# A change to a kernel

A Trainium2 kernel in raw Bass. Each change is traced through the code before it is run; then its result is given, and at the end why.

## The inputs

From the reference program:

~~~python
D_MODEL = 1024
BATCH = 1
SEQ = 512
DEPTH = 1
DEC_BATCH = 8
DEC_SEQ = 4
PAST_LEN = 4096
PAGE_SIZE = 128
HEAD_DIM = 64
NSA_HEADS = 8
NSA_KV_GROUPS = 2
NSA_REP = NSA_HEADS // NSA_KV_GROUPS
NSA_N_BRANCH = 3
CMP_BLOCK = 32
CMP_STRIDE = 16
CMP_SPAN = CMP_BLOCK // CMP_STRIDE
CMP_HIDDEN = 128
SEL_BLOCK = 64
N_SEL = 16
NSA_WINDOW = 512
BLOCKS_PER_PAGE = PAGE_SIZE // SEL_BLOCK
DIL_CONFIGS = ((128, 1), (512, 4), (2048, 16))
N_DIL_GROUPS = 3
DIL_HEADS = 8
SGU_CHUNK = 128
SGU_GROUPS = 8
SGU_WIDTH = SGU_GROUPS * HEAD_DIM
D_FF = 4 * D_MODEL
N_BRANCHES = 3
NSA_Q_W = NSA_HEADS * HEAD_DIM
NSA_KV_W = NSA_KV_GROUPS * HEAD_DIM
DIL_W = DIL_HEADS * HEAD_DIM
COL_SPLITS = (NSA_Q_W, 2 * NSA_N_BRANCH * NSA_KV_W, NSA_N_BRANCH * NSA_HEADS, 3 * N_DIL_GROUPS * DIL_W, 2 * SGU_WIDTH, N_BRANCHES * D_MODEL)
D_IN = sum(COL_SPLITS)
SPLIT_POINTS = tuple(int(c) for c in np.cumsum(COL_SPLITS)[:-1])
BLOCK_Q = 128
SEL_Q_BLOCK = 32
FORCED_SCORE = 1e4
RMS_EPS = 1e-6
~~~

The reference program's inputs, by name, type and shape:

~~~text
x_prompt: float32 [1, 512, 1024]
x_sample: float32 [8, 4, 1024]
cache_cmp_kv: float32 [320, 1, 128, 2, 2, 64]
cache_sel_kv: float32 [320, 1, 128, 2, 2, 64]
cache_win_kv: float32 [8, 1, 512, 2, 2, 64]
cache_dil1_kv: float32 [8, 1, 128, 2, 8, 64]
cache_dil2_kv: float32 [8, 1, 512, 2, 8, 64]
cache_dil3_kv: float32 [8, 1, 2048, 2, 8, 64]
page_table: int32 [8, 32]
norm_mix_g: float32 [1, 1024]
w_in: float32 [1, 1024, 10008]
cmp_pe: float32 [1, 2, 32, 64]
cmp_w1: float32 [1, 2, 2048, 128]
cmp_b1: float32 [1, 2, 128]
cmp_w2: float32 [1, 2, 128, 64]
sgu_ln_g: float32 [1, 512]
sgu_ln_b: float32 [1, 512]
sgu_w: float32 [1, 8, 128, 128]
sgu_b: float32 [1, 8, 128]
w_branch_a: float32 [1, 512, 1024]
w_branch_b: float32 [1, 512, 1024]
w_branch_c: float32 [1, 512, 1024]
w_out: float32 [1, 1024, 1024]
norm_mlp_g: float32 [1, 1024]
w_up: float32 [1, 1024, 4096]
w_down: float32 [1, 4096, 1024]
norm_final_g: float32 [1024]
~~~

## The kernel

This version passes the check below. Parts that the changes do not touch are left out, as marked.

~~~python
from contextlib import ExitStack
import numpy as np
import concourse.bass as bass
from concourse import mybir
F32 = mybir.dt.float32
I32 = mybir.dt.int32
ALU = mybir.AluOpType
ACT = mybir.ActivationFunctionType
AX = mybir.AxisListType
P = 128
D = 1024
KD = D // P
SEQ = 512
B = 8
S = 4
# ... lines 16 to 18 left out
NI = SEQ // P
# ... lines 20 to 24 left out
R = 4
# ... lines 26 to 73 left out
    for at, d in ((C_MC, 1), (C_M4, 4), (C_M16, 16)):
# ... lines 75 to 85 left out
    at = np.arange(P)
# ... lines 87 to 135 left out
    at = 1304 + 4608
# ... lines 137 to 144 left out
    at = 1304 + 4608 + 1024
# ... lines 146 to 197 left out
        at = self.base + self.n
# ... lines 199 to 211 left out
def trunk(nc, t):
    ctx = ExitStack()
    with ctx:
# ... lines 215 to 232 left out
        names = ("const_landed g_landed sq_ready ss_ready std_ready h_ready w_used "
                 "dve_chain act_chain bulk_done out_done store_done".split())
        sm = {n: sem(n) for n in names}
# ... lines 236 to 288 left out
        att = sb("att", [P, 5904], pR)
# ... lines 290 to 305 left out
        gate_t = sb("gate_t", [24, NT], p1)
        uT = att[:, 0:4 * NT].rearrange("p (n q) -> p n q", n=4)
        vn = att[:, 4 * NT:4 * NT + (NI + 1) * 512].rearrange("p (i c) -> p i c", i=NI + 1)
        tmp = att[:, 5 * NT + 2560 - NT:5 * NT + 2560]
        tmp2 = att[:, 5 * NT + 2560:6 * NT + 2560]
        mean = sb("mean", [P, 1], p1)
        var = sb("var", [P, NI + 1], p1)
        ln_gb = sb("ln_gb", [P, 2, 512], p1)
        wsT = sb("wsT", [P, 8, P], p1)
        ws4 = sb("ws4", [NS, 8, NS], p1)
        bs = sb("bs", [P, 4, P + NS], p1)
        rcol = sb("rcol", [P, NI + 1], p1)
        s_t_read = sem("t_read")
        s_t_readS = sem("t_readS")
        s_tr_ready = sem("tr_ready")
        s_tr_read = sem("tr_read")
        s_gexp = sem("gate_tanh")
        s_gate = sem("gate_ready")
        s_uo = sem("u_ready")
        s_vz = sem("v_bank_ready")
        s_vz_read = sem("v_rows_scaled")
        s_gel0 = sem("v_rows_squared")
        s_xg = sem("input_weighted")
        s_rr = sem("deviations_turned")
        s_gel1 = sem("gelu_square")
        s_gel2 = sem("gelu_inner")
        s_gel3 = sem("gelu_tanh")
        s_ln = sem("ln_centred")
        s_lnv = sem("ln_squares_summed")
        s_std = sem("ln_deviation")
        s_v_ready = sem("v_ready")
        s_ws = sem("spatial_weights_ready")
        s_mix = sem("mixed_ready")
        s_rows = sem("gate_rows_landed")
        s_scr = sem("scratch_written")
        s_sgl = sem("sgu_landed")
        s_cw = sem("cmp_weights_landed")
        s_stat = sem("rows_written")
        def squares_pe(pe, k):
            pe.wait_ge(sm["sq_ready"], k + 1)
            for hf in range(2):
                last = pe.matmul(banks[hf][:, 0:HT], ones, sq(k)[:, HT * hf:HT * hf + HT],
                                 start=(k == 0), stop=(k == KD - 1))
            if k == KD - 1:
                last.then_inc(sm["ss_ready"], 1)
        ROWS = (NI,) + tuple(range(NI))
        def rows_of(i):
            return P if i < NI else NS
        def v_bank(i):
            return banks[4 + i] if i < NI else banks[3]
        def v_product(pe, i, k):
            m = rows_of(i)
            return pe.matmul(v_bank(i)[0:m, :], xT[:, k, i * P:i * P + m],
                             ring_slot(wr, U_V + k // 2)[:, (k % 2) * 512:(k % 2) * 512 + 512],
                             start=(k == 0), stop=(k == KD - 1))
        def t_tile(pe, wr, u, n, turn=0, per=0, m=P):
            unit_landed(pe, u, turn, per)
            w = ring_slot(wr, u)
            for k in range(KD):
                pe.matmul(banks[n % 2][0:m, 0:HT], w[:, k * P:k * P + m], hT[:, k, 0:HT],
                          start=(k == 0), stop=(k == KD - 1))
            for k in range(KD):
                last = pe.matmul(banks[2 + n % 2][0:m, 0:HT], w[:, k * P:k * P + m],
                                 hT[:, k, HT:NT], start=(k == 0), stop=(k == KD - 1))
            return last
# ... lines 371 to 377 stand in the diff
        s_xl = [sem("even_keys_landed"), sem("even_values_landed"), sem("odd_pages_landed")]
        s_x = sem("chunk_summed")
        def chunk_home(c):
            return cx_even[c % 2] if c // 2 % 2 == 0 else cx_odd[:, c % 2, :]
        def chunk_landed(eng, c):
            eng.wait_ge(s_xl[c % 2 if c // 2 % 2 == 0 else 2], 256 * (c // 4 + 1))
        def page_of(page, v):
            return t["cmp_pages"][bass.ds(page, 1), v, :, :].rearrange("o p n -> (o p) n")
        def load_even(sp, q, v):
            for i in range(16):
                if i % 8 == 0:
                    pages = page_numbers(mybir.EngineType.SP, q // 2 * PAGES + 16 * (q % 2) + i, 8)
                sp.dma_start(cx_even[v][:, P * i:P * i + P], page_of(pages[i % 8], v)
                             ).then_inc(s_xl[v], 16)
        def load_odd(sp, q):
            for i in range(16):
                if i % 8 == 0:
                    pages = page_numbers(mybir.EngineType.SP, q // 2 * PAGES + 16 * (q % 2) + i, 8)
                sp.dma_start(cx_odd[:, :, P * i:P * i + P],
                             t["cmp_pages"][bass.ds(pages[i % 8], 1), :, :, :].rearrange(
                                 "o v p n -> p (o v) n")).then_inc(s_xl[2], 16)
        with nc.Block() as block:
            @block.sync
            def _(sp):
                sp.dma_start(con[:, 0:C_HEAD], t["con"][:, 0:C_HEAD]).then_inc(sm["const_landed"], 16)
                sp.dma_start(norm_g[:, :, :], t["norm_g"]).then_inc(sm["const_landed"], 16)
                for k in range(KD):
                    sp.dma_start(xT[:, k, :], t["xT"][:, k, :]).then_inc(x_landed[k], 16)
                    if k in (0, 3):
                        load_units(sp, wr, k // 3, 1)
                load_units(sp, wr, 2, RING - 2)
                sp.dma_start(con[:, C_HEAD:C_M4], t["con"][:, C_HEAD:C_M4]).then_inc(s_sgl, 16)
                sp.dma_start(con[:, C_M1:], t["con"][:, C_M1:]).then_inc(s_sgl, 16)
                sp.dma_start(row[:, R_SGU:], t["row"][:, R_SGU:]).then_inc(s_sgl, 16)
                sp.dma_start(ln_gb[:, 0, :], t["ln_g"].to_broadcast([P, 512])
                             ).then_inc(s_sgl, 16)
                sp.dma_start(ln_gb[:, 1, :], t["ln_b"].to_broadcast([P, 512])
                             ).then_inc(s_sgl, 16)
                sp.dma_start(wsT[:, :, :], t["wsT"]).then_inc(s_sgl, 16)
                sp.dma_start(ws4[:, :, :], t["ws4"]).then_inc(s_sgl, 16)
                for hh in range(2):
                    sp.dma_start(bs[hh * DH:hh * DH + DH, :, :],
                                 t["bs"][hh:hh + 1].to_broadcast([DH, 4, P + NS])).then_inc(s_sgl, 16)
                sp.dma_start(pt[:, :], t["page_table"]).then_inc(s_sgl, 16)
                load_units(sp, wr, RING, U_DIL - RING)
                sp.dma_start(w1[:, :, :, :], t["w1"]).then_inc(s_cw, 16)
                sp.dma_start(w2[:, :, :], t["w2"]).then_inc(s_cw, 16)
                sp.dma_start(pe_t[:, :, :], t["pe_t"]).then_inc(s_cw, 16)
                sp.dma_start(b1[:, :], t["b1"]).then_inc(s_cw, 16)
                sp.wait_ge(s_ws, 1)
                sp.wait_ge(sm["w_used"], 16)
                load_even(sp, 0, 0)
                sp.wait_ge(s_t_read, 14)
                sp.wait_ge(s_t_readS, 10)
                sp.dma_start(t["kvT"], kvT[:, :, :]).then_inc(sm["out_done"], 16)
                sp.dma_start(t["kvS"], kvS[:, :, :]).then_inc(sm["out_done"], 16)
                load_even(sp, 0, 1)
                sp.wait_ge(s_v_ready, NI + 1)
                sp.dma_start(t["sgu_v"], vn[0:NS, NI, :]).then_inc(sm["out_done"], 16)
                sp.wait_ge(s_tr_read, 4)
                for g in range(G):
# ... lines 439 to 444 stand in the diff
                bulk_copies(pool, 4)
            @block.scalar
            def _(act):
                ch = Chain(act, sm["act_chain"])
                for k in range(KD):
                    act.wait_ge(x_landed[k], 16)
                    act.activation(sq(k), xT[:, k, :], ACT.Square).then_inc(sm["sq_ready"], 1)
                act.wait_ge(sm["const_landed"], 32)
                act.wait_ge(sm["ss_ready"], 1)
                for hf in range(2):
                    last = act.activation(rstd[:, HT * hf:HT * hf + HT], banks[hf][:, 0:HT], ACT.Sqrt,
                                          scale=1.0 / D, bias=con[:, C_EPS:C_EPS + 1])
                last.then_inc(sm["std_ready"], 1)
                def a_half(n):
                    act.wait_ge(sm["w_used"], n + 5)
                    dst = qaT[:, n, :] if n < 4 else kvT[:, n - 8, :]
                    act.activation(dst[:, 0:HT], banks[n % 2][:, 0:HT], ACT.Copy).then_inc(s_t_read, 1)
                for i, at in enumerate(ROWS):
                    m = rows_of(at)
                    act.wait_ge(s_vz_read, i + 1)
                    if i:
                        act.wait_ge(s_lnv, i)
                    act.activation(tmp[0:m, 0:512], vn[0:m, at, :], ACT.Square).then_inc(s_gel0, 1)
                    act.wait_ge(s_gel2, i + 1)
                    act.activation(tmp2[0:m, 0:512], tmp2[0:m, 0:512], ACT.Tanh,
                                   scale=GELU_C).then_inc(s_gel3, 1)
                    act.wait_ge(s_ln, i + 1)
                    act.activation(tmp[0:m, 0:512], vn[0:m, at, :], ACT.Square,
                                   accum_out=var[0:m, at:at + 1]).then_inc(s_lnv, 1)
                    if i >= 2:
                        a_half(i - 2)
                a_half(3)
                for n in range(4):
                    act.wait_ge(sm["w_used"], 9 + n)
                    if n:
                        act.wait_ge(s_uo, n)
                    else:
                        act.wait_ge(s_lnv, NI + 1)
                    bP, bS = banks[n % 2], banks[2 + n % 2]
                    act.activation(uT[:, n, 0:HT], bP[:, 0:HT], ACT.Copy)
                    act.activation(uT[:, n, HT:NT], bS[:, 0:HT], ACT.Copy)
                    act.activation(tmp[:, 0:HT], bP[:, 0:HT], ACT.Square)
                    act.activation(tmp[:, HT:NT], bS[:, 0:HT], ACT.Square).then_inc(s_t_read, 1)
                    act.wait_ge(s_gel2, 6 + n)
                    act.activation(tmp2[:, :], tmp2[:, :], ACT.Tanh, scale=GELU_C).then_inc(s_gel3, 1)
                act.activation(var[:, :], var[:, :], ACT.Sqrt, scale=1.0 / 512,
                               bias=con[:, C_EPS + 1:C_EPS + 2]).then_inc(s_std, 1)
                for n in range(8, 14):
                    a_half(n)
                act.wait_ge(sm["w_used"], 19)
                act.activation(gate_t[:, 0:HT], banks[0][0:24, 0:HT], ACT.Tanh, scale=0.5)
                act.activation(gate_t[:, HT:NT], banks[2][0:24, 0:HT], ACT.Tanh,
                               scale=0.5).then_inc(s_t_read, 1)
            @block.vector
            def _(dve):
                ch = dve_chain.on(dve)
                dve.wait_ge(sm["const_landed"], 32)
                ch.count(dve.memset(var[:, :], 1.0))
                for k in range(KD):
                    dve.wait_ge(sm["sq_ready"], k + 1)
                    dve.tensor_scalar(xT[:, k, :], xT[:, k, :], norm_g[:, 0, k:k + 1], None,
                                      ALU.mult).then_inc(s_xg, 1)
                dve.wait_ge(sm["std_ready"], 1)
                dve.reciprocal(rstd[:, :], rstd[:, :]).then_inc(s_stat, 1)
                dve.wait_ge(s_stat, 1)
# ... lines 510 to 699 left out
        s_sread = sem("scores_read")
# ... lines 701 to 703 left out
        s_tp = sem("group_ready")
# ... lines 705 to 712 left out
        hid = sb("hid", [HID, 2, 2, G, NSEG + 2], p2)
        hsq = att[:, 5376:5376 + G * NSEG].rearrange("p (g s) -> p g s", g=G)
        cx_diff = (sb("cx_diff", [P, UNIT], p2)[:, :],
                   cxp[:, :, :, :].rearrange("p v j n -> p (v j n)")[:, 0:UNIT])
        w_diff = (qkS[:, :, :, :].rearrange("p a b q -> p (a b q)")[:, 0:UNIT], con[:, C_M4:C_M4 + UNIT])
        s_wd = sem("weights_subtracted")
        s_xd = sem("segments_subtracted")
        s_xe = sem("chunk_first_half_read")
        s_xa = sem("chunk_joined")
        s_hs = sem("cmp_hidden_squared")
        s_hi = sem("cmp_hidden_inner")
        s_ht = sem("cmp_hidden_tanh")
        s_ho = sem("cmp_hidden_ready")
        def hidden_pe(pe, kv):
            if kv:
                pe.wait_ge(s_c2, 1)
            for hf in range(2):
                for jj in range(JJ):
                    last = pe.matmul(banks[4 + hf][:, 0:2 * SEGP + 2], w1[:, kv, 8 * hf + jj, :],
                                     cxp[:, kv, jj, :], start=(jj == 0), stop=(jj == JJ - 1))
            last.then_inc(s_hid, 1)
        def second_pe(pe):
            pe.wait_ge(s_c6, 2)
            for g in range(G):
                pe.matmul(banks[4][g * DH:g * DH + DH, 0:NC_P], w2[:, 0, :], hidp[:, 0, g, 0:NC_P],
                          start=True, stop=True)
            for g in range(G):
                last = pe.matmul(banks[5][0:NC_P, g * DH:g * DH + DH], hidp[:, 1, g, 0:NC_P],
                                 w2[:, 1, :], start=True, stop=True)
            last.then_inc(s_ck, 1)
        def bias_dve(dve, ch, kv):
            dve.wait_ge(s_hid, kv + 1)
            x = bias[:, kv:kv + 1]
            ch.link(dve.tensor_tensor(x, banks[4][:, 2 * SEGP:2 * SEGP + 1], b1[:, kv:kv + 1],
                                      ALU.add))
            dve.tensor_tensor(x, x, banks[5][:, 2 * SEGP + 1:2 * SEGP + 2],
                              ALU.add).then_inc(s_bias, 1)
        def hidden_act(act, kv):
            act.wait_ge(s_bias, kv + 1)
            act.activation(hidp[:, kv, :, :],
                           banks[4][:, 0:2 * SEGP].rearrange("p (g s) -> p g s", g=G),
                           ACT.Identity, bias=bias[:, kv:kv + 1]).then_inc(s_c1, 1)
            act.wait_ge(s_c2, kv + 1)
            act.activation(sqp[:, kv, :, 0:NC_P], hidp[:, kv, :, 0:NC_P], ACT.Square).then_inc(s_c3, 1)
        def tanh_act(act, kv):
            act.wait_ge(s_c4, kv + 1)
            x = sqp[:, kv, :, 0:NC_P]
            act.activation(x, x, ACT.Tanh, scale=GELU_C * GELU_A).then_inc(s_c5, 1)
        def join_dve(dve, kv):
            dve.wait_ge(s_c1, kv + 1)
            h = hidp[:, kv, :, 0:NC_P]
            dve.tensor_tensor(h, h, banks[5][:, 0:2 * SEGP].rearrange(
                "p (g s) -> p g s", g=G)[:, :, 1:SEGP], ALU.add).then_inc(s_c2, 1)
        def inner_dve(dve, kv):
            h, q = hidp[:, kv, :, 0:NC_P], sqp[:, kv, :, 0:NC_P]
            dve.wait_ge(s_c3, kv + 1)
            dve.scalar_tensor_tensor(out=q, in0=q, scalar=1.0 / GELU_A, in1=h, op0=ALU.add,
                                     op1=ALU.mult).then_inc(s_c4, 1)
        def outer_dve(dve, kv):
            h, q = hidp[:, kv, :, 0:NC_P], sqp[:, kv, :, 0:NC_P]
            dve.wait_ge(s_c5, kv + 1)
            dve.scalar_tensor_tensor(out=h, in0=q, scalar=1.0, in1=h, op0=ALU.add,
                                     op1=ALU.mult).then_inc(s_c6, 1)
        PAIRS = [(r, i) for i in range(NI - 1, -1, -1) for r in range(R)]
        def pair(n):
            r, i = PAIRS[n]
# ... lines 779 to 788 stand in the diff
            return FIRST_GROUP2[n] + projects(n, False) + {"flip": k, "sum": PAIRS[n][1] + 2}[kind]
        def group2_free_pe(pe, n):
            if n >= 2:
                pe.wait_ge(s_ptc, n - 1)
        def tiles2(n):
            return att[:, 2560 * (n % 2):2560 * (n % 2) + 2560].rearrange("p (h c) -> p h c", h=2)
        flat_b = obT[:, :, :].rearrange("p t q -> p (t q)")
        flipped = [flat_b[:, 0:1024], flat_b[:, 1024:2048]]
        flipped_c = [att[:, 5120:5248], att[:, 5248:5376]]
        class Parts:
            def __init__(self):
                self.n, self.left = 0, 3 * CHUNKS_FIRST
            def step(self):
                self.left = min(6, 3 * CHUNKS - self.n)
            def take(self, n=None):
                n = self.left if n is None else min(n, self.left)
                self.left -= n
                self.n += n
                return range(self.n - n, self.n)
        def diff_pool(pool, c):
            chunk_landed(pool, c)
            if c >= 2:
                pool.wait_ge(s_x, c - 1)
            elif c == 1:
                pool.wait_ge(s_hid, 2)
            x = chunk_home(c).rearrange("p (a e n) -> p a e n", a=16, e=2)
            pool.tensor_tensor(cx_diff[c % 2].rearrange("p (a n) -> p a n", a=16),
                               x[:, :, 0, :], x[:, :, 1, :], ALU.subtract).then_inc(s_xd, 1)
        def weights_pool(pool, kv):
            pool.tensor_tensor(w_diff[kv].rearrange("p (j h) -> p j h", j=JJ),
                               w1[:, kv, 0:JJ, :], w1[:, kv, JJ:2 * JJ, :],
                               ALU.subtract).then_inc(s_wd, 1)
        def parts_pe(pe, parts):
            for n in parts:
                c, part = n // 3, n % 3
                kv = c % 2
                if part == 0:
                    chunk_landed(pe, c)
                    if c >= 2:
                        pe.wait_ge(s_xa, c - 1)
                if part == 2:
                    if c < 2:
                        pe.wait_ge(s_wd, kv + 1)
                    pe.wait_ge(s_xd, c + 1)
                x = chunk_home(c).rearrange("p (a e g j m) -> p a e g j m", a=16, e=2, g=G, j=JJ)
                d = cx_diff[c % 2].rearrange("p (a g j m) -> p a g j m", a=16, g=G, j=JJ)
                for jj in range(JJ):
                    w, rows = ((w1[:, kv, jj, :], x[:, :, 1, :, jj, :]),
                               (w1[:, kv, JJ + jj, :], x[:, :, 0, :, jj, :]),
                               (w_diff[kv][:, P * jj:P * jj + P], d[:, :, :, jj, :]))[part]
                    last = pe.matmul(
                        banks[6 + c % 2][:, P * part:P * part + P].rearrange(
                            "p (g a m) -> p g a m", g=G, m=4),
                        w, rows.rearrange("p a g m -> p g a m"), start=(jj == 0), stop=(jj == JJ - 1))
                if part == 2:
                    last.then_inc(s_x, 1)
        def chunk_blocks(c, shift):
            b, h, kv = c // 4, c // 2 % 2, c % 2
            at = 1 + P * h - shift
            return hid[:, b % 2, kv, :, at:at + P].rearrange("p g (m e) -> p g m e", e=2)
        def chunk_product(c, part):
            return banks[6 + c % 2][:, P * part:P * part + P].rearrange("p (g m) -> p g m", g=G)
        def both(x):
            return x.unsqueeze(3).to_broadcast([P, G, 64, 2])
        def parts_act(act, parts):
            for n in parts:
                c = n // 3
                if n % 3 < 2:
                    continue
# ... lines 858 to 864 stand in the diff
            for n in parts:
                c = n // 3
                if n % 3 < 2:
                    continue
                dve.wait_ge(s_xe, c + 1)
                even = chunk_blocks(c, 0)[:, :, :, 0]
                ch.link(dve.tensor_tensor(even, even, chunk_product(c, 2), ALU.add))
                x = chunk_blocks(c, 1)
                dve.tensor_tensor(x, x, both(chunk_product(c, 1)), ALU.add).then_inc(s_xa, 1)
        def square_act(act, n, kv):
            b = n // 2
            act.wait_ge(s_xa, 4 * b + 4)
            if b or kv:
                act.wait_ge(s_ho, 2 * b + kv)
            act.activation(hsq[:, :, 0:NC_S], hid[:, b % 2, kv, :, 1:1 + NC_S],
                           ACT.Square).then_inc(s_hs, 1)
        def inner_unit_dve(dve, n, kv):
            b = n // 2
            q = hsq[:, :, 0:NC_S]
            dve.wait_ge(s_hs, 2 * b + kv + 1)
            dve.scalar_tensor_tensor(out=q, in0=q, scalar=1.0 / GELU_A,
                                     in1=hid[:, b % 2, kv, :, 1:1 + NC_S],
                                     op0=ALU.add, op1=ALU.mult).then_inc(s_hi, 1)
        def tanh_unit_act(act, n, kv):
            b = n // 2
            act.wait_ge(s_hi, 2 * b + kv + 1)
            act.activation(hsq[:, :, 0:NC_S], hsq[:, :, 0:NC_S], ACT.Tanh,
                           scale=GELU_C * GELU_A).then_inc(s_ht, 1)
        def outer_unit_dve(dve, n, kv):
            b = n // 2
            h = hid[:, b % 2, kv, :, 1:1 + NC_S]
            dve.wait_ge(s_ht, 2 * b + kv + 1)
# ... lines 897 to 903 stand in the diff
            h = hid[:, b % 2]
            for g in range(G):
                pe.matmul(bank[g * DH:g * DH + DH, 0:NC_S], w2[:, 0, :], h[:, 0, g, 1:1 + NC_S],
                          start=True, stop=True)
            for c, m in enumerate((P, NC_S - P)):
                for g in range(G):
                    to = 256 + c * P + g * DH
                    last = pe.matmul(bank[0:m, to:to + DH], h[:, 1, g, 1 + c * P:1 + c * P + m],
# ... lines 912 to 918 stand in the diff
            act.activation(vc[:, b, 0, :], bank[:, 256:256 + P], ACT.Copy, scale=0.5)
            act.activation(vc[0:P - 1, b, 1, :], bank[0:P - 1, 256 + P:512], ACT.Copy,
                           scale=0.5).then_inc(s_ptc, 1)
        def scores2_ab_pe(pe, n):
            r, i, w = pair(n)
            if n:
                pe.wait_ge(s_sread, 2 * n)
            for m, kv in ((0, 2), (2, 4)):
                for hh in range(2):
                    p = slice(hh * DH, hh * DH + DH)
                    last = pe.matmul(banks[m + hh][:, 0:w], qaT[p, r, i * P:i * P + P], kvT[p, kv, 0:w],
                                     start=True, stop=True)
            last.then_inc(s_sc, 1)
        def scores2_c_pe(pe, n):
            r, i, w = pair(n)
            pe.wait_ge(s_sread, 2 * n + 1)
            for hh in range(2):
                p = slice(hh * DH, hh * DH + DH)
                last = pe.matmul(banks[hh][:, 0:NC_P], qaT[p, r, i * P:i * P + P], kcP[p, :],
                                 start=True, stop=True)
            last.then_inc(s_sc, 1)
        def flip2_pe(pe, n, k):
            r, i, w = pair(n)
            at = group2_at(n, "flip", k)
            tiles = range(4 * k, 4 * k + 4)
            pe.wait_ge(s_prob, 2 * n + (1 if tiles[-1] < 2 * i + 2 else 2))
            group2_free_pe(pe, at)
            for m in tiles:
                hh, c = m // (2 * i + 2), m % (2 * i + 2)
                last = pe.transpose(banks[4 + at % 2][:, (m % 4) * P:(m % 4) * P + P],
                                    tiles2(n)[:, hh, c * P:c * P + P], ident)
            last.then_inc(s_tp, 1)
        def flip2_c_pe(pe, n):
            r, i, w = pair(n)
            at = group2_at(n, "flip", i + 1)
            group2_free_pe(pe, at)
            for hh in range(2):
                last = pe.transpose(banks[4 + at % 2][0:NC_P, hh * P:hh * P + P],
                                    tiles2(n)[:, hh, 2 * w:2 * w + NC_P], ident)
            last.then_inc(s_tp, 1)
        def flip2_act(act, n, k):
            r, i, w = pair(n)
            at = group2_at(n, "flip", k)
            act.wait_ge(s_tp, at + 1)
            m, left = 4 * k, 4
            while left:
                hh, c = m // (2 * i + 2), m % (2 * i + 2)
                these = min(left, 2 * i + 2 - c)
                last = act.activation(flipped[hh][:, c * P:c * P + these * P],
                                      banks[4 + at % 2][:, (m % 4) * P:(m % 4) * P + these * P], ACT.Copy)
                m, left = m + these, left - these
            last.then_inc(s_ptc, 1)
        def flip2_c_act(act, n):
            r, i, w = pair(n)
            at = group2_at(n, "flip", i + 1)
            act.wait_ge(s_tp, at + 1)
            for hh in range(2):
                last = act.activation(flipped_c[hh][0:NC_P, :],
                                      banks[4 + at % 2][0:NC_P, hh * P:hh * P + P], ACT.Copy)
            last.then_inc(s_ptc, 1)
        def values2_pe(pe, n):
            r, i, w = pair(n)
            at = group2_at(n, "sum")
            pe.wait_ge(s_ptc, at)
            keys = [(kv, kt) for kv in range(2) for kt in range(i + 1)]
# ... lines 984 to 992 left out
            last.then_inc(s_tp, 1)
        def values2_act(act, n):
            r, i, w = pair(n)
            at = group2_at(n, "sum")
            act.wait_ge(s_tp, at + 1)
            act.activation(oaT[:, r, i * P:i * P + P], banks[4 + at % 2][:, 0:P],
                           ACT.Copy).then_inc(s_ptc, 1)
        def mask2_ab_dve(dve, ch, n):
# ... lines 1001 to 1004 left out
            if n >= 2:
                dve.wait_ge(s_tp, group2_at(n - 2, "sum"))
# ... lines 1007 to 1039 left out
                                          accum_out=att_d[:, n % 2, 3 * hh + k:3 * hh + k + 1])
                last.then_inc(s_exp, 1)
        def norm2_dve(dve, ch, n):
            r, i, w = pair(n)
            T, d = tiles2(n), att_d[:, n % 2, :]
            d3 = d.rearrange("p (h k) -> p h k", h=2)
            dve.wait_ge(s_exp, 2 * n + 2)
            valid = con[:, C_CMV + 32 * i:C_CMV + 32 * i + NC_P]
            ch.count(dve.tensor_tensor(T[:, 0, 2 * w:2 * w + NC_P], T[:, 0, 2 * w:2 * w + NC_P], valid,
                                       ALU.mult))
            ch.link(dve.tensor_tensor(T[:, 1, 2 * w:2 * w + NC_P], T[:, 1, 2 * w:2 * w + NC_P], valid,
                                      ALU.mult))
            ch.link(dve.tensor_reduce(d3[:, :, 0], T[:, :, 2 * w:2 * w + NC_P], AX.X, ALU.add))
            ch.link(dve.tensor_scalar(d3[:, :, 0], d3[:, :, 0], 1e-30, None, ALU.max))
            ch.link(dve.reciprocal(d, d))
            gates = gate_n[:, i, :].rearrange("p (h r k) -> p h r k", h=2, r=R)[:, :, r, :]
            ch.link(dve.tensor_tensor(d3, d3, gates, ALU.mult))
            for hh in range(2):
                if hh:
                    for g in range(2):
                        x = T[:, g, 2 * w:2 * w + NC_P]
                        ch.count(dve.tensor_scalar(x, x, d[:, 3 * g:3 * g + 1], None, ALU.mult))
                for k in range(2):
                    x = T[:, hh, w * k:w * k + w]
                    ins = dve.tensor_scalar(x, x, d[:, 3 * hh + 1 + k:3 * hh + 2 + k], None, ALU.mult)
                    if k == 0:
                        ch.count(ins)
                    else:
                        ins.then_inc(s_prob, 1)
        with nc.Block() as block:
            @block.sync
            def _(sp):
                for q in range(1, CHUNKS // 2):
                    if q % 2:
                        if q >= 3:
                            sp.wait_ge(s_x, 2 * q - 2)
                        load_odd(sp, q)
                    else:
                        for v in range(2):
                            sp.wait_ge(s_x, 2 * q - 3 + v)
                            load_even(sp, q, v)
                sp.wait_ge(s_x, CHUNKS)
                load_units(sp, wr, U_DIL, RING)
            @block.gpsimd
            def _(pool):
                pool.wait_ge(s_cw, 64)
                for kv in range(2):
                    weights_pool(pool, kv)
                    diff_pool(pool, kv)
                for c in range(2, 4):
                    diff_pool(pool, c)
                pool.wait_ge(s_scr, 48)
                pool.dma_start(bgate[:, :, :], t["scr_gate"].rearrange(
                    "(t j) g s r c -> (j g s r) t c", t=2)).then_inc(s_rows, 16)
                for i in range(2):
                    for b in range(B):
                        pool.dma_start(t["new_win"][b, 512 - S:512, P * i:P * i + P],
                                       newn[S * b:S * b + S, 2 + i, :]).then_inc(sm["store_done"], 16)
                for c in range(4, CHUNKS):
                    diff_pool(pool, c)
                pool.wait_ge(s_rows, 16)
                pool.wait_ge(sm["store_done"], 16 * 2 * B)
            @block.scalar
            def _(act):
                fill = Parts()
                for kv in range(2):
# ... lines 1106 to 1112 stand in the diff
                parts_act(act, fill.take(3))
                exp2_act(act, 0)
                parts_act(act, fill.take())
# ... lines 1116 to 1122 stand in the diff
                        project_act(act, n)
                    for k in range(i + 1):
                        flip2_act(act, n, k)
# ... lines 1126 to 1139 stand in the diff
                        project_act(act, n)
            @block.vector
            def _(dve):
                ch = dve_chain.on(dve)
                fill = Parts()
                dve.wait_ge(s_cw, 64)
                ch.count(dve.memset(hid[:, :, :, :, 0:1], 0))
                for kv in range(2):
                    for g in range(G):
                        for j2 in range(2):
                            src = kvT[g * DH:g * DH + DH, kv, :].rearrange(
                                "p (a s j t) -> p t a j s", a=SEQ // P, s=8, t=2)[:, j2]
                            dst = cxp[j2 * DH:j2 * DH + DH, kv, :, SEGP * g:SEGP * g + SEGP]
                            ch.count(dve.tensor_copy(dst.rearrange("p j (a s) -> p a j s", s=8), src))
                    dve.tensor_copy(cxp[:, kv, :, 2 * SEGP:2 * SEGP + 2],
                                    pe_t[:, kv, :].rearrange("p (f j) -> p j f", f=2)).then_inc(s_cx, 1)
                mask2_ab_dve(dve, ch, 0)
                for kv in range(2):
                    bias_dve(dve, ch, kv)
                    join_dve(dve, kv)
                for kv in range(2):
# ... lines 1161 to 1167 stand in the diff
                parts_dve(dve, ch, fill.take())
                for n in range(len(PAIRS)):
                    r, i, w = pair(n)
                    more = n + 1 < len(PAIRS)
# ... lines 1172 to 1188 stand in the diff
                        out, x, y = (("T1", "T3", "B11"), ("T2", "B22", "T1"), ("T3", "B22", "T3"),
                                     ("T4", "B21", "T2"))[n // 2]
                        ch.link(dve.tensor_tensor(HH[out], HH[x], HH[y], ALU.subtract))
                    parts_dve(dve, ch, fill.take())
            @block.tensor
            def _(pe):
                fill = Parts()
                scores2_ab_pe(pe, 0)
                pe.wait_ge(s_cw, 64)
                parts_pe(pe, fill.take(2))
# ... lines 1199 to 1207 stand in the diff
                for n in range(len(PAIRS)):
                    r, i, w = pair(n)
                    more = n + 1 < len(PAIRS)
                    fill.step()
                    if more:
                        scores2_ab_pe(pe, n + 1)
                    parts_pe(pe, fill.take(1 if i == 3 else 2))
                    if projects(n, False):
                        project_pe(pe, n)
                    for k in range(i + 1):
                        flip2_pe(pe, n, k)
                        parts_pe(pe, fill.take(1))
                        if k == 0 and more:
                            scores2_c_pe(pe, n + 1)
                    flip2_c_pe(pe, n)
                    parts_pe(pe, fill.take(1))
                    values2_pe(pe, n)
                    parts_pe(pe, fill.take())
                    if projects(n, True):
                        project_pe(pe, n)
        p2.close()
        p12.close()
        p3 = ExitStack()
        dq2 = sb("dq", [P, 2, 9, NT], p3)
        dv3 = sb("dv", [P, 3, SEQ], p3)
        w1f = w1[:, :, :, :].rearrange("p k j h -> p (k j h)")
        probsT = w1f[:, 0:2560]
        newd = w1f[0:NS, 2560:2560 + 6 * P].rearrange("p (n c) -> p n c", n=6)
        sum1, sum2 = w1f[:, 3328:3840], att[:, 5120:5632]
        px = att[:, 5632:5632 + HT]
        u2, u3 = con[:, C_MC:C_MC + HT], con[:, C_CMP:C_CMP + HT]
        s_hf = sem("product_ready")
        s_px = sem("first_product_kept")
        s_ps = sem("product_summed")
        s_pw = sem("weights_summed")
        s_gt = sem("gate_tanh_ready")
        s_st = [sem("dil_tiles_stored0"), sem("dil_tiles_stored1")]
        s_nd = sem("new_dil_rows_stored")
        s_m4 = sem("dilated_masks_landed")
        s_row = sem("samples_masks_landed")
        s_sr, s_fl, s_fa = s_sread, s_tp, s_ptc
        s_gs = [x_landed[6], x_landed[7]]
        STEPS = 16
        DPAIRS = 20 + (GP - 4) // 2
        DORDER = (1, 2, 6, 7, 4, 5, 3)
        DREAD = {2: 1, 6: 2, 7: 3, 4: 4, 5: 6, 3: 7}
        def step_of(b):
            t, i = b // 4, b % 4
            w, wc = P * (i + 1), P * min(2, i + 1)
            return t, i, w, wc, max(0, i - 1), 2 * (i + 1) + min(2, i + 1)
        def flip_groups(b):
            return -(-2 * step_of(b)[5] // 4)
        FIRST_GROUP = [0]
        for b in range(STEPS):
            FIRST_GROUP += [FIRST_GROUP[-1] + (5 if b % 4 == 0 else 0) + flip_groups(b) + 1]
        def group_at(b, kind, k):
            at = FIRST_GROUP[b]
            if kind == "turn":
                return at + k
            at += 5 if b % 4 == 0 else 0
            return at + (k if kind == "flip" else flip_groups(b))
        def group_bank(n):
            return banks[4 + n % 2]
        def head(b, hh):
            return att[:, 2560 * (b % 2) + 1280 * hh:2560 * (b % 2) + 1280 * hh + 1280]
# ... lines 1273 to 1277 left out
            def take(self, n=None):
                n = self.left if n is None else min(n, self.left)
                self.left -= n
                self.n += n
                return range(self.n - n, self.n)
# ... lines 1283 to 2574 left out
        with nc.Block() as block:
            @block.sync
            def _(sp):
# ... lines 2578 to 2581 left out
                for hf in range(2):
                    for m in range(2 if hf == 0 else 4):
                        n = 4 if hf == 0 else 2
                        sp.wait_ge(sm["h_ready"], 3 * KD + KD * hf + n * m + n)
                        sp.dma_start(t["yT"][:, n * m:n * m + n, HT * hf:HT * hf + HT],
                                     hT[:, n * m:n * m + n, HT * hf:HT * hf + HT]
                                     ).then_inc(sm["out_done"], 16)
# ... lines 2589 to 2795 left out
        with nc.Block() as block:
            @block.sync
            def _(sp):
                sp.wait_ge(sm["out_done"], 48 + 16 * 6)
# ... lines 2800 to 2866 left out
    kv = o["kvT"].transpose(2, 1, 0).reshape(1, 1, SEQ, 3, 2, G, DH)
# ... lines 2868 to 2879 left out
~~~

## The check

Each version is built for the chip and then run in the instruction-level simulator with its race detector on. The run must end, and the outputs must be finite and agree with the reference within bounds. A version can fail by a data race, a semaphore race, a deadlock, NaN or inf, wrong values, a read of memory that it has not written, or a refusal by the build. The simulator fills memory that was never written with NaN and refuses most reads of bytes that still belong to an earlier tile. The race detector takes semaphore waits and drains, with what follows from them, as order. Queue order serves between TensorE's matmuls and transposes, except in the row-tile case below; on another engine it does not order a compute instruction's write after an earlier compute instruction's read, whatever the distance. It also counts as data races, when nothing orders them, two engines on one PSUM bank and 32-partition quadrant, reads included; two matmuls from different row tiles of one tiling mode into one bank and quadrant; and two Pool instructions in which different Q7 cores both read or both write the same 16 partitions, the cores being counted from each operand's start partition. A wait on an engine's compute instruction covers its earlier compute instructions. Most reads of SBUF or PSUM bytes last written under another tensor's name are refused, padding included.

## Change 1, to the kernel above

~~~diff
--- before.py
+++ after.py
@@ -371,7 +371,7 @@
         def mix_bank(n):
             return banks[(1, 4, 5, 0)[n]]
         CHUNKS = 4 * B
-        CHUNKS_FIRST = 4
+        CHUNKS_FIRST = 2
         NBLOCKS = 32
         cx_even = (wr[:, 2:4, :].rearrange("p u n -> p (u n)"), row[:, 0:2 * UNIT])
         cx_odd = wr[:, :, :].rearrange("p (h u) n -> p h (u n)", h=3)[:, 0::2, :]
@@ -439,6 +439,7 @@
                     sp.dma_start(t["scr_gate"][:, g].rearrange("b s r c -> b s (r c)"),
                                  gate_s[:, 12 * g:12 * g + 12]).then_inc(s_scr, 16)
                 sp.dma_start(t["scr_v"], newn[:, 0:2, :]).then_inc(s_scr, 16)
+                sp.wait_ge(sm["out_done"], 48)
             @block.gpsimd
             def _(pool):
                 pool.wait_ge(s_sgl, 16 * 10)
@@ -779,10 +780,11 @@
             return r, i, P * (i + 1)
         FIRST_GROUP2 = [0]
         for n in range(len(PAIRS)):
-            FIRST_GROUP2 += [FIRST_GROUP2[-1] + PAIRS[n][1] + 3 + (n % 2 == 1)]
+            FIRST_GROUP2 += [FIRST_GROUP2[-1] + PAIRS[n][1] + 3 + (
+                n % 2 == 0 and n > 0 or n == len(PAIRS) - 1)]
         GROUPS2 = FIRST_GROUP2[-1]
         def projects(n, last):
-            return n % 2 == 1 and (n == len(PAIRS) - 1) == last
+            return n == len(PAIRS) - 1 if last else n % 2 == 0 and n > 0
         def group2_at(n, kind, k=0):
             if kind == "project":
                 return FIRST_GROUP2[n + 1] - 1 if projects(n, True) else FIRST_GROUP2[n]
@@ -858,7 +860,7 @@
                 b = c // 4
                 act.wait_ge(s_x, c + 1)
                 if c % 4 == 0 and b >= 2:
-                    act.wait_ge(s_tp, group2_at(2 * b - 3, "project") + 1)
+                    act.wait_ge(s_tp, group2_at(2 * b - 2, "project") + 1)
                 act.activation(chunk_blocks(c, 0), both(chunk_product(c, 0)), ACT.Identity,
                                bias=bias[:, c % 2:c % 2 + 1]).then_inc(s_xe, 1)
         def parts_dve(dve, ch, parts):
@@ -897,7 +899,7 @@
             dve.scalar_tensor_tensor(out=h, in0=hsq[:, :, 0:NC_S], scalar=1.0, in1=h, op0=ALU.add,
                                      op1=ALU.mult).then_inc(s_ho, 1)
         def project_pe(pe, n):
-            b, at = n // 2, group2_at(n, "project")
+            b, at = (n - 1) // 2, group2_at(n, "project")
             bank = banks[4 + at % 2]
             pe.wait_ge(s_ho, 2 * b + 2)
             group2_free_pe(pe, at)
@@ -912,7 +914,7 @@
                                      w2[:, 1, :], start=True, stop=True)
             last.then_inc(s_tp, 1)
         def project_act(act, n):
-            b, at = n // 2, group2_at(n, "project")
+            b, at = (n - 1) // 2, group2_at(n, "project")
             bank = banks[4 + at % 2]
             act.wait_ge(s_tp, at + 1)
             act.activation(kc[:, b, 0:NC_S], bank[:, 0:NC_S], ACT.Copy, scale=0.5)
@@ -1106,7 +1108,7 @@
                     hidden_act(act, kv)
                 for kv in range(2):
                     tanh_act(act, kv)
-                parts_act(act, fill.take(6))
+                parts_act(act, fill.take(3))
                 act.wait_ge(s_ck, 1)
                 act.activation(kcP[:, :], banks[4][:, 0:NC_P], ACT.Copy, scale=0.5)
                 act.activation(vcP[:, :], banks[5][0:NC_P, 0:P], ACT.Copy, scale=0.5).then_inc(s_ckr, 1)
@@ -1116,7 +1118,7 @@
                 for n in range(len(PAIRS)):
                     r, i, w = pair(n)
                     fill.step()
-                    if n % 2 == 0:
+                    if n % 2 == 1:
                         square_act(act, n, 0)
                     parts_act(act, fill.take(1 if i == 3 else 2))
                     if projects(n, False):
@@ -1126,14 +1128,14 @@
                         parts_act(act, fill.take(1))
                     flip2_c_act(act, n)
                     parts_act(act, fill.take(1))
-                    if n % 2 == 0:
+                    if n % 2 == 1:
                         tanh_unit_act(act, n, 0)
                     if n + 1 < len(PAIRS):
                         exp2_act(act, n + 1)
-                    if n % 2 == 0:
+                    if n % 2 == 1:
                         square_act(act, n, 1)
                     values2_act(act, n)
-                    if n % 2 == 0:
+                    if n % 2 == 1:
                         tanh_unit_act(act, n, 1)
                     parts_act(act, fill.take())
                     if projects(n, True):
@@ -1161,7 +1163,7 @@
                     inner_dve(dve, kv)
                 for kv in range(2):
                     outer_dve(dve, kv)
-                parts_dve(dve, ch, fill.take(6))
+                parts_dve(dve, ch, fill.take(3))
                 max2_dve(dve, ch, 0)
                 parts_dve(dve, ch, fill.take(3))
                 norm2_dve(dve, ch, 0)
@@ -1172,17 +1174,17 @@
                     fill.step()
                     if more:
                         mask2_ab_dve(dve, ch, n + 1)
-                    if n % 2 == 0:
+                    if n % 2 == 1:
                         inner_unit_dve(dve, n, 0)
                     parts_dve(dve, ch, fill.take(1 if i == 3 else 2))
                     if more:
                         max2_dve(dve, ch, n + 1)
                     parts_dve(dve, ch, fill.take(i + 2))
-                    if n % 2 == 0:
+                    if n % 2 == 1:
                         outer_unit_dve(dve, n, 0)
                     if more:
                         norm2_dve(dve, ch, n + 1)
-                    if n % 2 == 0:
+                    if n % 2 == 1:
                         inner_unit_dve(dve, n, 1)
                         outer_unit_dve(dve, n, 1)
                     elif n < 8:
@@ -1199,9 +1201,9 @@
                 for kv in range(2):
                     pe.wait_ge(s_cx, kv + 1)
                     hidden_pe(pe, kv)
-                    parts_pe(pe, fill.take(1 + 2 * kv))
+                    parts_pe(pe, fill.take(1))
                 second_pe(pe)
-                parts_pe(pe, fill.take(3))
+                parts_pe(pe, fill.take(1))
                 pe.wait_ge(s_ckr, 1)
                 scores2_c_pe(pe, 0)
                 parts_pe(pe, fill.take())
~~~

### Trace

1. The hunks, in order.
- `CHUNKS_FIRST` 4 to 2: `Parts` opens with 6 parts instead of 12.
- SP, first block: a new `sp.wait_ge(sm["out_done"], 48)`.
- `FIRST_GROUP2` and `projects`: projection moves from odd steps to even steps above 0, plus step 15 at its end. This touches `s_tp`, `s_ptc` and banks 4 and 5.
- `parts_act`: the reuse wait on `hid` names step 2b-2.
- `project_pe`, `project_act`: `b = (n - 1) // 2`.
- ACT: prologue `take(3)`; square and tanh units move to odd n (`s_hs`, `s_ht`).
- DVE: prologue `take(3)`; inner and outer units move to odd n (`s_hi`, `s_ho`); the `elif n < 8` branch on `HH` therefore runs at even n.
- PE: prologue takes become 2, 1, 1, 1 and the rest.

2. Part counts. `CHUNKS` = 32, so there are 96 parts. The prologue does chunks 0 and 1, and step n does chunks 2n+2 and 2n+3. Step 0: chunks 2 and 3; step 7: 16 and 17; step 14: 30 and 31, ending at 96. At step 15 `min(6, 0)` leaves nothing. Batch b owns chunks 4b to 4b+3, so it is complete after step 2b. Each engine takes 6 in the prologue: PE 2+1+1+1+1, ACT 3+3, DVE 3+3+0.

3. Can the shorter prologue deadlock? PE emits parts 0, 1; `hidden_pe(0)`; part 2; `hidden_pe(1)`; part 3; `second_pe`; part 4; the `s_ckr` wait; `scores2_c_pe(0)`; part 5. Part 2 needs `s_wd` 1 and `s_xd` 1, from Pool's first two instructions, which do not wait for `s_hid`. Part 5 needs `s_xd` 2; Pool's `diff_pool` for c = 1 waits `s_hid` 2, which comes earlier on PE. ACT's `take(3)` needs `s_x` 1, set by part 2, before it waits `s_ck`, set by `second_pe`. It sets `s_ckr` without needing part 5. Had ACT kept `take(6)`, it would wait for part 5 behind `s_ckr`; the hunk changes that too. DVE's first `take(3)` needs `s_xe` 1, then `max2_dve`, then `s_xe` 2, which ACT gives after `exp2_act(0)`. No cycle.

4. Group numbers. A step has i+1 value flips, one compressed flip and one sum, which is i+3, and a projection when flagged. Steps 0 to 3 (i = 3): 6, 6, 7, 6, so `FIRST_GROUP2` = 0, 6, 12, 19, 25. At n = 2 the projection is group 12, flips are 13 to 16, the compressed flip 17 (`"flip"`, k = i+1 = 4) and the sum 12+1+5 = 18; step 3 begins at 19. At n = 15 (i = 0): flip +0, compressed flip +1, sum +2, projection `FIRST_GROUP2[16] - 1` = +3. PE and ACT both place a non-last projection after the first take and before the flips, so emission order equals numbering. Seven even steps plus the last make 8 projections, as before (odd 1 to 15), so `GROUPS2` is unchanged for later use of `s_tp` and `s_ptc`.

5. Batch numbers. Square and tanh use `n // 2` at n = 2b+1, giving b. Projection at n = 2b+2 gives `(n - 1) // 2` = b: n = 2 gives 0, n = 8 gives 3, n = 14 gives 6, and n = 15 gives 7. All eight batches are covered once.

6. Does the unit find its data ready? `square_act(1, 0)` waits `s_xa` 4, chunks 0 to 3, which DVE finishes in step 0. At n = 7, b = 3 it waits 16: chunk 15 belongs to step 6. At n = 15 it waits 32: chunk 31 belongs to step 14. `s_ho` waits are 2b+kv against two increments per batch, in order.

7. Cycle inside an odd step? Take n = 1, i = 3. ACT: square 0, one part, four flips each with a part, compressed flip, sixth part, tanh 0, `exp2_act(2)`, square 1, `values2_act`, tanh 1. DVE: mask, inner 0, one part, max, five parts, outer 0, `norm2_dve(2)`, inner 1, outer 1. The sixth part on DVE needs `s_xe` from ACT, which precedes tanh 0. Tanh 0 needs inner 0, already passed. `norm2_dve(2)` needs `exp2_act(2)`, after tanh 0. Square 1 needs `s_ho` from outer 0, which precedes `norm2_dve`. PE's parts need `s_xa` from the previous step's chunks, and its flips need `s_prob` from the previous step's norm. With i = 0, at n = 13, ACT has taken 2+1+1 = 4 parts before tanh 0 and DVE 2+2 = 4 before outer 0. No cycle.

8. Projection at n = 2: PE waits `s_ho` 2, which outer 1 of step 1 gives; that needs tanh 1 of step 1, after `values2_act(1)`, whose `values2_pe(1)` is already issued. At n = 15 PE waits `s_ho` 16 after `values2_pe(15)`; ACT's `values2_act(15)` comes before tanh 1. Both close.

9. Is `hid` overwritten too soon? There are two slots, `b % 2`. Chunk 4b is written at step 2b-1; the slot's former batch b-2 is projected at step 2(b-2)+2 = 2b-2. The wait names exactly that group plus one. For b = 2: chunk 8 at step 3 waits group 12, `s_tp` 13. For b = 7: step 13 waits the projection of step 12. The last projection also frees nothing still needed. DVE's adds follow through `s_xe`. The step-1 unit reads slot 0 while chunks 4 and 5 go to slot 1.

10. Product banks 6 and 7. PE's part 0 of chunk c waits `s_xa` c-1, so the join of c-2 has finished. ACT waits `s_x`, set only after part 2, and DVE waits `s_xe`. No two engines meet in a bank. Page and difference buffers hang on `s_x` counts by chunk, still 32 in total: `load_even(2, v)` waits 1+v, met in the prologue, and `load_odd(1)` has no wait, so step 0's chunks 2 and 3 can land.

11. What order did the old prologue supply that is now gone? Previously chunks 2 and 3, loaded by SP after its last stores, were consumed before step 0. Now `mask2_ab_dve(1)` comes before chunk 2 is consumed. With NT = 544 (SEQ 512 plus 32 rows), the `sgu_v` store reads `vn` row block NI at `att` 2176+2048 = 4224 to 4736, inside `tiles2(1)`, 2560 to 5120. Could step 0 write there while that DMA reads? The new wait for 48 covers exactly three 16-increments, `kvT`, `kvS` and `sgu_v`. SP reaches the end of its first-block program only afterwards, before the second block. The total also fits: the last wait is 48+96, with six `yT` stores. The three increments all have to arrive, so the wait is unambiguous, and later increments are issued after it.

12. The three `s_scr` stores are not covered by that wait. They read `gate_s` and `newn`; Pool waits `s_scr` 48 before its reads of the scratch. The declarations of both are left out, so an overlap with step 0's writes cannot be shown.

13. `HH` subtractions now run at n = 0, 2, 4, 6; `n // 2` is 0 to 3 in the same order, with `ch.link`. At n = 0 six parts precede them on DVE (1+5), so chunk 3 has already landed. Where `HH` is allocated and loaded is left out; nothing printed contradicts the earlier start.

14. Weighing. Counts, groups, slots and the waits all moved together by one step. The riskiest new access is step 0's write to `tiles2(1)` over the `sgu_v` source, closed by `sp.wait_ge(sm["out_done"], 48)`. The remaining doubt is unprinted placement of `gate_s`, `newn` and `HH`. The forecast is a pass.

Verdict before the run: it passes the check (chance of passing: 83 in 100).

### Result

The version passed the check. It also gave the right result on a Trainium2 chip.

## Why change 1 passed

A near version failed with a data race:

~~~text
RaceCondition: Single-core race (core 0)
WRITE(att) without proper synchronization with prior op READ(att) that updates out_done to 48, but this WRITE only waited on out_done >= 32. The prior op is SDMA packets on HWDGE queue of SP (qSPDynamicHW) engines 0,1,2,3,4,5,6,7,8,9,10,11,12,13,14,15 (#77 on engine 0).
Prior Instruction I-375 :  SP DMACopy wait:S[v_ready]>=5 out=[dt.float32@out_sgu_v_set:[[512, 32], [1, 512]]] in=[dt.float32@att_set+4224:[[5904, 32], [1, 512]]] queue=qSPDynamicHW mode=Copy oob_is_err=True cce_op=AluOpType.bypass single_packet=False ant_dge_precooked=True  update:S[out_done]+=16
[cut]
~~~

From that version to this one:

~~~diff
--- before.py
+++ after.py
@@ -440,4 +440,5 @@
                                  gate_s[:, 12 * g:12 * g + 12]).then_inc(s_scr, 16)
                 sp.dma_start(t["scr_v"], newn[:, 0:2, :]).then_inc(s_scr, 16)
+                sp.wait_ge(sm["out_done"], 48)
             @block.gpsimd
             def _(pool):
~~~

The easiest place to break is the `sgu_v` store. `sp.dma_start(t["sgu_v"], vn[0:NS, NI, :])` reads `att` from element 4224, 512 wide, on 32 partitions, as the message prints (`att_set+4224`, `[[5904, 32], [1, 512]]`). `tiles2(1)` is `att[:, 2560:5120]`, so step 0's tile write there can land on bytes that the DMA is still reading.

The new `sp.wait_ge(sm["out_done"], 48)` stands after the three stores that raise `out_done` by 16 each in that block: `kvT`, `kvS`, `sgu_v`. SP ends its part of the first block only when all three have completed, and the second block's writes to `att` follow.

The near version differs by that line alone. Its message names the `sgu_v` DMA as the prior reader, which brings `out_done` to 48, and says the write to `att` only waited on `out_done >= 32`. The writing instruction is cut; a tile write of the second block is likely.

The rule comes from the message: the write must be ordered after the DMA's read, here by a wait for the reader's full increment. The Trainium skill agrees on the chip side: only a DMA's complete semaphore increment shows that its data has moved. How 32 came to be covered is not pinned by the printed lines.

The trace in hindsight. The forecast was right. Step 11 decided it: 2176 + 2048 = 4224, the range 4224 to 4736 inside 2560 to 5120, and three increments making 48. The near version's message bears out the start at 4224, the width of 512 and the 48; the range 2560 to 5120 is `tiles2(1)` in the code. One clause of step 3 is false: ACT gives `s_xe` 2 before `exp2_act(0)`, not after it, because its second `parts_act(act, fill.take(3))` stands before `exp2_act(act, 0)` and the `fill.take()` after it takes nothing. The finding of no cycle still holds, since part 5 on PE follows `scores2_c_pe(0)` and does not need `exp2_act(0)`. Recounted: 96 parts, group 12 for the projection of step 2, 8 projections, 48 + 96 with six `yT` stores.

Step 11's account of the order lost with the old prologue is an inference; the message shows 32 covered, not by which path. Steps 12 and 13 rested on left-out lines (`gate_s`, `newn`, `HH`); the pass settles those doubts for the simulator's checks, and the right result on the chip is one run.

To carry over. When work that stood between a DMA store and the next write to its source is moved later, add up the store's semaphore and check that some wait before that write covers the store's own last increment, not just the earlier ones.
